# A change to a kernel

A Trainium2 kernel in raw Bass. Each change is traced through the code before it is run; then its result is given, and at the end why.

## The inputs

From the reference program:

~~~python
D_MODEL = 1024
BATCH = 1
SEQ = 512
DEPTH = 2
CHUNK = 64
Q_BLOCK = 128
A_WIDTH = D_MODEL // 2
CONV_WIDTH = 31
B_WIDTH = D_MODEL // 2
LRU_BLOCKS = 8
LRU_BLOCK_DIM = B_WIDTH // LRU_BLOCKS
LRU_CONV_WIDTH = 4
LRU_C = 8.0
IN_WIDTH = 2 * A_WIDTH + 2 * B_WIDTH
DIFF_HEADS = D_MODEL // 128
DIFF_HEAD_DIM = 64
DIFF_V_DIM = 2 * DIFF_HEAD_DIM
QK_WIDTH = DIFF_HEADS * 2 * DIFF_HEAD_DIM
V_WIDTH = DIFF_HEADS * DIFF_V_DIM
ROPE_THETA = 10000.0
D_FF = ((8 * D_MODEL // 3 + 255) // 256) * 256
LN_EPS = 1e-5
DN_ALPHA = (2 * DEPTH) ** 0.25
DN_BETA = (8 * DEPTH) ** -0.25
N_EVEN = (DEPTH + 1) // 2
N_ODD = DEPTH // 2
NEG_INF = -1e30
HEAD_DIM = 64
H_SB = 4
H_FOX = 4
H_MLA = 4
H_DIL = 4
N_HEADS_OUT = H_SB + H_FOX + H_MLA + H_DIL
D_MIX = N_HEADS_OUT * HEAD_DIM
MLA_Q_LORA = 256
MLA_KV_LORA = 128
MLA_NOPE = 64
MLA_ROPE = 32
MLA_V = HEAD_DIM
DIL_BRANCHES = ((128, 1), (512, 4), (2048, 16))
N_BR = len(DIL_BRANCHES)
N_SB = 3 * H_SB * HEAD_DIM
N_GROUPS = 4
TOP_K = 2
def setup_inputs(seed=0):
    out = dict(first_inputs(seed))
    for name, value in second_inputs(seed + 1).items():
        if name != "x":
            out[name + "_2"] = value
    return out
def setup_inputs(seed=0):
    import zlib
    import numpy as np
    out = dict(_drawn_inputs(seed))
    spreads = {}
    factors = {'even_b_in': 3.58,
     'even_conv_b': 4.077,
     'even_cnorm_g': 5.371,
     'even_cnorm_b': 6.999,
     'even_lru_conv_b': 3.647,
     'even_b_a': 42.303,
     'even_b_x': 33.098,
     'odd_subln_g': 5.683,
     'b_forget_2': 8.0,
     'g_cq_2': 8.0,
     'g_ckv_2': 5.064,
     'g_head_2': 3.994,
     'b_group_2': 23.966,
     'b_expert_2': 8.0}
    for name, (base, spread) in spreads.items():
        noise = np.random.default_rng([zlib.crc32(name.encode()), seed]).standard_normal(out[name].shape)
        drawn = base * np.exp(spread * noise) if base else spread * noise
        out[name] = __import__('jax').numpy.asarray(drawn.astype(out[name].dtype))
    for name, factor in factors.items():
        out[name] = (out[name] * factor).astype(out[name].dtype)
    return out
~~~

## The kernel

This version passes the check below. Parts that the changes do not touch are left out, as marked.

~~~python
from contextlib import ExitStack, contextmanager
import numpy as np
# ... lines 3 to 8 stand in the diff
AX = mybir.AxisListType
P = 128
T = 512
D = 1024
DT = D // P
QB = T // P
DEPTH = 2
FF = 2816
FT = FF // P
AT = 4
CONV = 31
LCONV = 4
HEADS1 = 8
ALPHA = (2 * DEPTH) ** 0.25
# ... lines 23 to 26 left out
EXPERTS = 16
# ... lines 28 to 34 stand in the diff
DIL_K, SB_K, FOX_K = 12, 18, 20
DIL_V, SB_V, FOX_V = 22, 28, 30
CKV, MISC = 32, 33
W_IN2_GROUPS = 9
MLA_Q, MLA_KV, FOX_C = 0, 12, 22
HID, GATE = 0, 4
ROPE0, ROPE1 = 64, 96
M_BAND, M_TRI, M_MOD4, M_MOD16, M_CHUNK, M_STRICT, M_KEEP = 0, 128, 256, 768, 1280, 1408, 1536
M_COLS = 1664
C_ID, C_ONE, C_HALF, C_ROT, C_ROTM = 0, 128, 256, 384, 512
# ... lines 45 to 51 left out
def columns(table):
    at, out = 0, {}
# ... lines 54 to 59 left out
class Counts:
    def __init__(self, eng):
        self.eng, self.n, self.turns = eng, {}, []
    def of(self, event, scale=1, more=0):
        total = self.n.get(event, 0) * scale + more
        for reg, per in self.turns:
            if per.get(event):
                total = reg * (per[event] * scale) + total
        return total
    def add(self, event, k=1):
        self.n[event] = self.n.get(event, 0) + k
    @contextmanager
    def loop(self, turns, per):
        before = dict(self.n)
        with self.eng.Fori(0, turns) as i:
            self.turns.append((i, per))
            yield i
            self.turns.pop()
        for event in self.n:
            assert self.n[event] - before.get(event, 0) in (0, per.get(event, 0)), (event, self.n, before, per)
        self.n = {e: before.get(e, 0) + turns * per.get(e, 0) for e in {**self.n, **per}}
def steps_of(kind):
    plan = []
    for qb in range(QB):
        if kind == "dil":
            lo = max(qb - 1, 0)
# ... lines 86 to 90 left out
        else:
            rows = {"sb": 64, "fox": 66, "mla": 96}[kind]
# ... lines 93 to 99 left out
def t_turns(kind):
    values = 3 if kind == "dil" else 1
    return 2 * (values + sum(-(-len(blocks_of(kind, s)) // 4) for s in steps_of(kind)))
PAIR = {"steps": 2 * QB}
STAGED = {"dil": 9, "diff": 3, "sb": 3, "fox": 7, "mla": 4}
def build(nc, a, out):
    es = ExitStack()
    with es:
        def sb(name, *shape, dt=F32):
            return es.enter_context(nc.sbuf_tensor("sb_" + name, list(shape), dt))
# ... lines 110 to 132 stand in the diff
        rec = shared[:, :, :].rearrange("p a t -> p (a t)")[:, 0:AT * 520].rearrange("p (j t) -> p j t", t=520)
# ... lines 134 to 137 left out
        ps = es.enter_context(nc.psum_tensor("ps", [P, 8, T], F32))
# ... lines 139 to 144 stand in the diff
        layer_in = sem("layer_in")
        gates_in = sem("gates_in")
        sg_ready = sem("sg_ready")
        norm_sum = sem("norm_sum")
        norm_dev = sem("norm_dev")
        norm_sq = sem("norm_sq")
        norm_var = sem("norm_var")
        norm_inv = sem("norm_inv")
        norm_rstd = sem("norm_rstd")
        norm_out = sem("norm_out")
        rot_full = [sem(f"rot_full{b}") for b in range(2)]
        rot_free = [sem(f"rot_free{b}") for b in range(2)]
        staged = [sem(f"staged{b}") for b in range(2)]
        scored = sem("scored")
        kept = sem("kept")
        max_ready = sem("max_ready")
        exp_done = sem("exp_done")
        p_ready = sem("p_ready")
        o_full = sem("o_full")
        o_free = sem("o_free")
        t_full = sem("t_full")
        t_free = sem("t_free")
        fox_rows = sem("fox_rows")
        kept_gate = sem("kept_gate")
        route_in = sem("route_in")
        route_exp = sem("route_exp")
        spread_in = sem("spread_in")
        spread_full = [sem(f"spread_full{b}") for b in range(2)]
        spread_free = [sem(f"spread_free{b}") for b in range(2)]
        out_done = sem("out_done")
        ENGINES = 3
        def settle(e):
            e.sem_inc(settled, 1)
        def phase_wait(e, c):
            e.wait_ge(phase_done, c.of("phase", ENGINES))
            settle(e)
        def phase(e, c):
            e.drain()
            e.sem_inc(phase_done, 1)
            c.add("phase")
            phase_wait(e, c)
# ... lines 186 to 213 stand in the diff
                    m = e.matmul(ps[:, 4, :], avg, data(j), start=j == 0, stop=j == n - 1)
# ... lines 215 to 225 left out
        def norm_dve(e, c, data, n, width, eps, centred=False, each=False, scaled=None):
# ... lines 227 to 232 left out
            for g in range(n if each else 1):
# ... lines 234 to 243 left out
                for j in [g] if each else range(n):
                    if scaled:
                        e.scalar_tensor_tensor(data(j), data(j), scaled(j), row, ALU.mult, ALU.mult)
                    else:
                        e.tensor_tensor(data(j), data(j), row, ALU.mult).then_inc(norm_out, 1)
# ... lines 249 to 264 left out
        def x_tile(j):
            return x[:, j, :]
        def o_tile(j):
            return o[:, j, :]
        def affine(params, gain, shift):
            def final(e, j, src):
                e.activation(x[:, j, :], src(j), ACT.Identity, bias=params[:, shift + j:shift + j + 1],
                             scale=params[:, gain + j:gain + j + 1])
# ... lines 273 to 443 left out
        def attend_dve(e, c, kind, pairs, o_first):
# ... lines 445 to 450 left out
            with c.loop(pairs, per_turn(kind)) as i:
                for what, t in order(kind):
# ... lines 453 to 471 left out
                    elif what == "head":
# ... lines 473 to 479 left out
                        for s, seg in enumerate(segs):
                            col = 4 + s if kind == "dil" else s
# ... lines 482 to 600 left out
        def spread_pe(e, c):
            for k in range(EXPERTS):
                e.wait_ge(spread_in, c.of("spread", 2, k + 1))
                e.wait_ge(spread_free[k % 2], c.of("spread", 1, k // 2 + 1))
# ... lines 605 to 609 left out
        def spread_act(e, c):
            for k in range(EXPERTS):
                e.wait_ge(spread_full[k % 2], c.of("spread", 1, k // 2 + 1))
                e.copy(big[:, GATE + k, :], ps[:, 1 + k % 2, :]).then_inc(spread_free[k % 2], 1)
            c.add("spread", EXPERTS // 2)
        block = es.enter_context(nc.Block())
# ... lines 616 to 622 stand in the diff
        def _(e):
            c = Counts(e)
            def load(dst, src, s):
# ... lines 626 to 632 stand in the diff
            load(masks[:, :], a["masks"], const_in)
# ... lines 634 to 646 left out
            with c.loop(LAYERS2, LAYER) as l:
# ... lines 648 to 660 left out
                e.wait_ge(fox_rows, c.of("fox", 8 * 16, 8 * 16))
# ... lines 662 to 668 left out
                load_tiles(e, c, 2, lambda i, b: a["w_out2"][l, i * RING + b], DT * P)
# ... lines 670 to 682 stand in the diff
            phase_wait(e, c)
            load(out, x[:, :, :], out_done)
            e.wait_ge(out_done, 16)
        @block.tensor
# ... lines 687 to 706 stand in the diff
                for g in range(2):
                    m = e.matmul(ps[:, 4 * g + j, :], gates_w[:, AT * g + j, :], big[:, 12 + j, :], start=True, stop=True)
                m.then_inc(sg_ready, 1)
# ... lines 710 to 720 stand in the diff
            attend_pe(e, c, "diff", HEADS1 // 2)
# ... lines 722 to 728 stand in the diff
            with c.loop(LAYERS2, LAYER) as l:
# ... lines 730 to 736 stand in the diff
# ... lines 737 to 739 left out
# ... lines 740 to 747 stand in the diff
# ... lines 748 to 751 left out
# ... lines 752 to 783 stand in the diff
                ln(o_tile)
        @block.scalar
        def _(e):
            c = Counts(e)
            e.sem_inc(exp_done, SETS)
            def ln(data, params, gain, shift):
                f = affine(params, gain, shift)
                norm_act(e, c, data, DT, centred=True, final=lambda e, j: f(e, j, data))
# ... lines 792 to 810 stand in the diff
            e.activation(small[:, 8:12], p1[:, COL1["lam"]:COL1["lam"] + AT], ACT.Abs)
            e.drain()
# ... lines 813 to 825 stand in the diff
            for j in range(AT):
# ... lines 827 to 835 left out
            norm_act(e, c, lambda j: big[:, 8 + j, :], AT, centred=True,
# ... lines 837 to 848 stand in the diff
            attend_act(e, c, "diff", HEADS1 // 2)
# ... lines 850 to 871 stand in the diff
# ... lines 872 to 881 left out
                e.activation(g, g, ACT.Ln, bias=1.0).then_inc(kept_gate, 1)
# ... lines 883 to 886 left out
                for b in (0, 2):
                    take_one(b, big[:, MLA_KV + b, :])
                c.add("group")
                phase(e, c)
                phase(e, c)
                attend_act(e, c, "mla", 2)
                attend_act(e, c, "fox", 2)
                attend_act(e, c, "sb", 2)
# ... lines 895 to 915 stand in the diff
        def _(e):
            c = Counts(e)
            def ln(data):
                norm_dve(e, c, data, DT, D, LN_EPS, centred=True)
# ... lines 920 to 950 stand in the diff
            def taps(src, width, weights, bias, dst):
                for j in range(AT):
                    e.tensor_scalar(dst(j), src(j, 0), col(weights, j), col(bias, j), ALU.mult, ALU.add)
                for k in range(1, width):
                    e.drain()
                    for j in range(AT):
                        e.scalar_tensor_tensor(dst(j), src(j, k), col(weights, AT * k + j), dst(j), ALU.mult, ALU.add)
# ... lines 958 to 972 stand in the diff
# ... lines 973 to 1000 left out
            for j in range(AT):
                e.tensor_tensor_scan(root[:, j, :], h[:, j, :], gi[:, j, :], 0.0, ALU.mult, ALU.add)
# ... lines 1003 to 1013 stand in the diff
            attend_dve(e, c, "diff", HEADS1 // 2, 0)
# ... lines 1015 to 1035 stand in the diff
                phase(e, c)
# ... lines 1037 to 1043 left out
                e.wait_ge(kept_gate, c.of("fox", 1, 1))
# ... lines 1045 to 1049 left out
                e.memset(big[64:65, FOX_C, :], 1.0)
# ... lines 1051 to 1059 stand in the diff
                rope_dve(e, c, 2, cosm, sinm, lambda i, b: i * 2 + (MLA_Q + b))
# ... lines 1061 to 1065 left out
                phase(e, c)
# ... lines 1067 to 1093 stand in the diff
    r = np.zeros((P, P), np.float32)
    for start, width in rows:
        half = width // 2
# ... lines 1097 to 1100 left out
def constants():
# ... lines 1102 to 1127 left out
    tabs[ROPE0:ROPE1, 2, :], tabs[ROPE0:ROPE1, 3, :] = np.tile(cos, (2, 1)), np.tile(sin, (2, 1))
    return masks, consts, tabs
def by_tile(w, cols=P):
    *lead, k, n = w.shape
    m = len(lead)
# ... lines 1133 to 1138 stand in the diff
    return np.ascontiguousarray(np.concatenate(parts, axis=1))
def lay_out(i):
# ... lines 1141 to 1144 left out
    b_in = g["even_b_in"][0].reshape(16, P)[order].reshape(-1)
    gates = np.zeros((P, 2 * AT, P), np.float32)
# ... lines 1147 to 1158 left out
    at = {"sb": 0, "fox": 768, "f": 1536, "cq": 1540, "ckv": 1796, "kr": 1924, "dil": 1956}
# ... lines 1160 to 1176 left out
    return {
# ... lines 1178 to 1184 stand in the diff
    }
# ... lines 1186 to 1196 left out
~~~

## The check

Each version is built for the chip and then run in the instruction-level simulator with its race detector on. The run must end, and the outputs must be finite and agree with the reference within bounds. A version can fail by a data race, a semaphore race, a deadlock, NaN or inf, wrong values, a read of memory that it has not written, or a refusal by the build. The simulator fills memory that was never written with NaN and refuses most reads of bytes that still belong to an earlier tile.

## Change 1, to the kernel above

~~~diff
--- before.py
+++ after.py
@@ -3,6 +3,7 @@
 import concourse.bass as bass
 from concourse import mybir
 F32 = mybir.dt.float32
+F32R = mybir.dt.float32r
 U32 = mybir.dt.uint32
 ALU = mybir.AluOpType
 ACT = mybir.ActivationFunctionType
@@ -28,7 +29,7 @@
 GROUPS = 4
 ET = 4
 RING = 4
-SLOT = FT * P
+SLOT = FT * P // 2
 BIG = 34
 LAYERS2 = 2
 DIL_Q, SB_Q, FOX_Q, CQ = 0, 6, 8, 10
@@ -110,23 +111,39 @@
         def sem(name):
             return es.enter_context(nc.semaphore(name))
         x = sb("x", P, DT, T)
-        o = sb("o", P, DT, T)
-        big = sb("big", P, BIG, T)
-        shared = sb("shared", P, 10, T)
         ring = sb("ring", P, RING, SLOT)
+        w_hi = sb("w_hi", P, 2, SLOT, dt=F32R)
+        w_lo = sb("w_lo", P, 2, SLOT, dt=F32R)
         tabs = sb("tabs", P, 4, T)
         masks = sb("masks", P, M_COLS)
         consts = sb("consts", P, C_COLS)
         p1 = sb("p1", P, NP1)
         p2 = sb("p2", P, NP2)
-        probs = sb("probs", P, 2, 1280)
-        probs_t = sb("probs_t", P, 10, P)
-        scan = sb("scan", P, T)
-        vtok = sb("vtok", P, 1024)
         stat = sb("stat", P, 2, 16)
         small = sb("small", P, 40)
         route = sb("route", P, QB, 96)
         picks = sb("picks", P, QB, 8, dt=U32)
+        arena = es.enter_context(nc.sbuf_tensor("arena", [P, 2560 + 1280 + 512 + 1024 + (BIG + 10 + DT) * T], F32))
+        base = nc.sbuf_base - 4 * arena.shape[1]
+        def at(name, offset, *shape, dt=F32):
+            return nc.alloc_sbuf_tensor_at("at_" + name, list(shape), dt, offset=base + 4 * offset)
+        probs = at("probs", 0, P, 2, 1280)
+        probs_t = at("probs_t", 2560, P, 10, P)
+        scan = at("scan", 3840, P, T)
+        vtok = at("vtok", 4352, P, 1024)
+        big_at = 5376
+        big = at("big", big_at, P, BIG, T)
+        shared_at = big_at + BIG * T
+        shared = at("shared", shared_at, P, 10, T)
+        o_at = shared_at + 10 * T
+        o = at("o", o_at, P, DT, T)
+        h_hi = at("h_hi", 0, P, FT, T, dt=F32R)
+        h_lo = at("h_lo", FT * T, P, FT, T, dt=F32R)
+        h_raw = shared[:, 0:2, :]
+        high = (at("high_hi", shared_at + 2 * T, P, DT, T, dt=F32R), at("high_lo", o_at, P, DT, T, dt=F32R))
+        low = (at("low_hi", big_at + 16 * T, P, DT, T, dt=F32R), at("low_lo", big_at + 24 * T, P, DT, T, dt=F32R))
+        eh_hi = at("eh_hi", shared_at + 2 * T, P, ET, T, dt=F32R)
+        eh_lo = at("eh_lo", shared_at + 6 * T, P, ET, T, dt=F32R)
         sq = shared
         st_q, st_k, st_v = shared[:, 0:3, :], shared[:, 3:6, :], shared[:, 6:9, :]
         u_buf = o[:, :, :].rearrange("p a t -> p (a t)")[:, 0:AT * 544].rearrange("p (j t) -> p j t", t=544)
@@ -139,6 +156,11 @@
         w_full = [sem(f"w_full{b}") for b in range(RING)]
         tile_done = [sem(f"tile_done{b}") for b in range(RING)]
         bank_free = [sem(f"bank_free{b}") for b in range(RING)]
+        hi_done = [sem(f"hi_done{b}") for b in range(RING)]
+        slot_split = [sem(f"slot_split{b}") for b in range(RING)]
+        act_hi = sem("act_hi")
+        act_split = sem("act_split")
+        hid_done = sem("hid_done")
         phase_done = sem("phase_done")
         const_in = sem("const_in")
         settled = sem("settled")
@@ -186,28 +208,118 @@
         def load_tiles(e, c, groups, srcs, width):
             with c.loop(groups, {"group": 1}) as i:
                 for b in range(RING):
-                    e.wait_ge(tile_done[b], c.of("group", 1, 1))
+                    e.wait_ge(slot_split[b], c.of("group", 1, 1))
                     src = srcs(i, b)
                     e.dma_start(ring[:, b, 0:width], src).then_inc(w_full[b], 16)
                 c.add("group")
-        def mul_tiles(e, c, groups, kt, rhs, rows=P):
+        def split_act(e, c, width, b, ahead):
+            e.wait_ge(w_full[b], c.of("group", 16, 16 + 16 * ahead))
+            e.activation(w_hi[:, b % 2, 0:width], ring[:, b, 0:width], ACT.Copy).then_inc(hi_done[b], 1)
+        def split_dve(e, c, width, b, ahead):
+            e.wait_ge(hi_done[b], c.of("group", 1, 1 + ahead))
+            e.tensor_tensor(w_lo[:, b % 2, 0:width], ring[:, b, 0:width], w_hi[:, b % 2, 0:width].bitcast(F32),
+                            ALU.subtract).then_inc(slot_split[b], 1)
+        def take_tiles(e, c, groups, split, width, take, start=True, end=True, loop=True):
+            def group(i, last):
+                for b in range(RING):
+                    e.wait_ge(tile_done[b], c.of("group", 1, 2))
+                    m = take(i, b)
+                    if m is not None:
+                        m.then_inc(bank_free[b], 1)
+                    if b < 2 or not last:
+                        split(e, c, width, (b + 2) % RING, b // 2)
+                c.add("group")
+            if start:
+                for b in range(2):
+                    split(e, c, width, b, 0)
+            turns = groups - 1 if end else groups
+            if turns > 1 and loop:
+                with c.loop(turns, {"group": 1}) as i:
+                    group(i, False)
+            else:
+                for i in range(turns):
+                    group(i, False)
+            if end:
+                group(groups - 1, True)
+        def hidden_tiles(e, c, split, take):
+            for b in range(2):
+                split(e, c, DT * P, b, 0)
+            def group(i, last):
+                for b in range(RING):
+                    e.wait_ge(tile_done[b], c.of("group", 1, 2))
+                    m = take(i, b)
+                    if m is not None:
+                        m.then_inc(bank_free[b], 1)
+                    if b < 2 or not last:
+                        split(e, c, DT * P, (b + 2) % RING, b // 2)
+                c.add("group")
+            with c.loop(FT // 2 - 1, {"group": 1, "hidden": 2}) as i:
+                group(i, False)
+            group(FT // 2 - 1, True)
+        def expert_tiles(e, c, split, take):
+            def group(k, g, last):
+                width = DT * P if g < 2 else ET * P
+                ahead = DT * P if g in (0, 3) else ET * P
+                for b in range(RING):
+                    e.wait_ge(tile_done[b], c.of("group", 1, 2))
+                    m = take(k, g, b)
+                    if m is not None:
+                        m.then_inc(bank_free[b], 1)
+                    if b < 2:
+                        split(e, c, width, b + 2, 0)
+                    elif not last:
+                        split(e, c, ahead, b - 2, 1)
+                c.add("group")
+            for b in range(2):
+                split(e, c, DT * P, b, 0)
+            with c.loop(EXPERTS - 1, {"group": 4, "hidden": ET}) as k:
+                for g in range(4):
+                    group(k, g, False)
+            for g in range(4):
+                group(EXPERTS - 1, g, g == 3)
+        def mul3(e, out_, k, cols, b, rhs_hi, rhs_lo, start, stop):
+            hi, lo = w_hi[:, b % 2, k * cols:(k + 1) * cols], w_lo[:, b % 2, k * cols:(k + 1) * cols]
+            e.matmul(out_, hi, rhs_hi, start=start, stop=False)
+            e.matmul(out_, hi, rhs_lo, start=False, stop=False)
+            return e.matmul(out_, lo, rhs_hi, start=False, stop=stop)
+        def mul_tiles(e, c, groups, halves):
             with c.loop(groups, {"group": 1}) as i:
                 for b in range(RING):
-                    e.wait_ge(w_full[b], c.of("group", 16, 16))
+                    e.wait_ge(slot_split[b], c.of("group", 1, 2))
                     e.wait_ge(bank_free[b], c.of("group", 1, 1))
-                    for k in range(kt):
-                        m = e.matmul(ps[0:rows, b, :], ring[:, b, k * rows:(k + 1) * rows], rhs(k),
-                                     start=k == 0, stop=k == kt - 1)
+                    for k in range(DT):
+                        m = mul3(e, ps[:, b, :], k, P, b, halves[0][:, k, :], halves[1][:, k, :], k == 0, k == DT - 1)
                     m.then_inc(tile_done[b], 1)
                 c.add("group")
-        def take_tiles(e, c, groups, take):
-            with c.loop(groups, {"group": 1}) as i:
-                for b in range(RING):
-                    e.wait_ge(tile_done[b], c.of("group", 1, 2))
-                    take(i, b).then_inc(bank_free[b], 1)
-                c.add("group")
-        def skip_tiles(c, groups):
-            c.add("group", groups)
+        def halve_act(e, c, halves, src):
+            for j in range(DT):
+                e.activation(halves[0][:, j, :], src(j), ACT.Copy).then_inc(act_hi, 1)
+        def halve_dve(e, c, halves, src):
+            for j in range(DT):
+                e.wait_ge(act_hi, c.of("halves", 1, j + 1))
+                e.tensor_tensor(halves[1][:, j, :], src(j), halves[0][:, j, :].bitcast(F32), ALU.subtract)\
+                    .then_inc(act_split, 1)
+            c.add("halves", DT)
+        def halve_pe(e, c):
+            e.wait_ge(act_split, c.of("halves", 1, DT))
+            settle(e)
+            c.add("halves", DT)
+        def silu_act(e, c, b, j):
+            e.wait_ge(hid_done, c.of("hidden", 1, 1))
+            c.add("hidden")
+            return e.activation(h_raw[:, j % 2, :], ps[:, b, :], ACT.Silu)
+        def hidden_dve(e, c, b, j, hi, lo, gate=None):
+            e.wait_ge(bank_free[b - 1], c.of("group", 1, 2))
+            c.add("hidden")
+            h = h_raw[:, j % 2, :]
+            e.tensor_tensor(h, h, ps[:, b, :], ALU.mult).then_inc(bank_free[b], 1)
+            e.drain()
+            if gate is not None:
+                e.tensor_tensor(h, h, gate, ALU.mult)
+                e.drain()
+            e.tensor_copy(hi, h)
+            e.drain()
+            e.tensor_tensor(lo, h, hi.bitcast(F32), ALU.subtract).then_inc(hid_done, 1)
         def norm_pe(e, c, data, n, avg, centred=False, each=False):
             if centred:
                 for j in range(n):
@@ -616,7 +728,7 @@
         LAYER = {"group": W_IN2_GROUPS + 2 + 2 + 4 * EXPERTS, "phase": 14, "layer": 1, "rope": 6 + 3, "steps": 2 * 8 * 4,
                  "routes": 1, "spread": EXPERTS // 2, "norm_sum": 2, "norm_dev": 2 * DT, "norm_out": 2 * DT,
                  "norm_sq": 3 * DT + 3, "norm_inv": 4 + DT, "norm_var": 4 + DT, "norm_rstd": 4 + DT, "fox": 1,
-                 "kept": 16, "turns": 2 * sum(t_turns(k) for k in ("dil", "mla", "fox", "sb")),
+                 "halves": 3 * DT, "hidden": EXPERTS * ET, "kept": 16, "turns": 2 * sum(t_turns(k) for k in ("dil", "mla", "fox", "sb")),
                  "st0": 2 * sum(STAGED[k] for k in ("dil", "mla", "fox", "sb")),
                  "st1": 2 * sum(STAGED[k] for k in ("dil", "mla", "fox", "sb"))}
         @block.sync
@@ -626,7 +738,7 @@
                 e.dma_start(dst, src).then_inc(s, 16)
             def feed_forward(layer):
                 load_tiles(e, c, FT // 2, lambda i, b: a["w_up" if b % 2 else "w_gate"][layer, i * 2 + b // 2], DT * P)
-                load_tiles(e, c, 2, lambda i, b: a["w_down"][layer, i * RING + b], FT * P)
+                load_tiles(e, c, 4, lambda i, b: a["w_down"][layer, i * RING + b], SLOT)
             load(x[:, :, :], a["x"], const_in)
             load(p1[:, :], a["p1"], const_in)
             load(consts[:, :], a["consts"], const_in)
@@ -670,13 +782,13 @@
                 with c.loop(EXPERTS, {"group": 4}) as k:
                     for half in range(2):
                         for b in range(RING):
-                            e.wait_ge(tile_done[b], c.of("group", 1, 1))
+                            e.wait_ge(slot_split[b], c.of("group", 1, 1))
                             e.dma_start(ring[:, b, 0:DT * P], a["w3" if b % 2 else "w1"][l, k, 2 * half + b // 2])\
                                 .then_inc(w_full[b], 16)
                         c.add("group")
                     for half in range(2):
                         for b in range(RING):
-                            e.wait_ge(tile_done[b], c.of("group", 1, 1))
+                            e.wait_ge(slot_split[b], c.of("group", 1, 1))
                             e.dma_start(ring[:, b, 0:ET * P], a["w2"][l, k, RING * half + b]).then_inc(w_full[b], 16)
                         c.add("group")
                 c.add("phase", 8)
@@ -687,20 +799,34 @@
         def _(e):
             c = Counts(e)
             e.sem_inc(scored, LEAD)
-            for s in (*tile_done, *bank_free, *rot_free, *spread_free, t_free, o_free):
+            for s in (*tile_done, *slot_split, *bank_free, *rot_free, *spread_free, t_free, o_free):
                 e.sem_inc(s, 1)
+            e.sem_inc(hid_done, 2)
             e.sem_inc(o_full, SETS)
             def ln(data):
                 norm_pe(e, c, data, DT, ones, centred=True)
                 phase(e, c)
             def feed_forward():
-                mul_tiles(e, c, FT // 2, DT, x_tile)
-                phase(e, c)
-                mul_tiles(e, c, 2, FT, lambda k: big[:, k, :])
+                halve_pe(e, c)
+                mul_tiles(e, c, FT // 2, high)
+                c.add("hidden", FT)
+                phase(e, c)
+                with c.loop(4, {"group": 1}) as i:
+                    for b in range(RING):
+                        e.wait_ge(slot_split[b], c.of("group", 1, 2))
+                        if b % 2 == 0:
+                            e.wait_ge(bank_free[b + 1], c.of("group", 1, 1))
+                        for k in range(FT // 2):
+                            kt = b % 2 * (FT // 2) + k
+                            m = mul3(e, ps[:, b - b % 2, :], k, P, b, h_hi[:, kt, :], h_lo[:, kt, :],
+                                     kt == 0, kt == FT - 1)
+                        m.then_inc(tile_done[b], 1)
+                    c.add("group")
                 phase(e, c)
                 ln(x_tile)
             e.wait_ge(const_in, 6 * 16)
-            mul_tiles(e, c, 4, DT, x_tile)
+            halve_pe(e, c)
+            mul_tiles(e, c, 4, low)
             phase(e, c)
             phase(e, c)
             for j in range(AT):
@@ -710,11 +836,13 @@
             phase(e, c)
             norm_pe(e, c, lambda j: big[:, 8 + j, :], AT, ones, centred=True)
             phase(e, c)
-            mul_tiles(e, c, 2, DT, lambda k: big[:, 8 + k, :])
+            halve_pe(e, c)
+            mul_tiles(e, c, 2, low)
             phase(e, c)
             ln(x_tile)
             feed_forward()
-            mul_tiles(e, c, 6, DT, x_tile)
+            halve_pe(e, c)
+            mul_tiles(e, c, 6, high)
             phase(e, c)
             rope_pe(e, c, HEADS1, consts[:, C_ROT:C_ROT + P], lambda i, b: i * 2 + b)
             phase(e, c)
@@ -722,7 +850,8 @@
             phase(e, c)
             norm_pe(e, c, o_tile, HEADS1, ones, each=True)
             phase(e, c)
-            mul_tiles(e, c, 2, DT, o_tile)
+            halve_pe(e, c)
+            mul_tiles(e, c, 2, low)
             phase(e, c)
             ln(x_tile)
             feed_forward()
@@ -730,7 +859,8 @@
                 e.wait_ge(layer_in, c.of("layer", 16, 16))
                 settle(e)
                 c.add("layer")
-                mul_tiles(e, c, W_IN2_GROUPS, DT, x_tile)
+                halve_pe(e, c)
+                mul_tiles(e, c, W_IN2_GROUPS, high)
                 phase(e, c)
                 for first in (DIL_Q, DIL_K):
                     rope_pe(e, c, 3, consts[:, C_ROT:C_ROT + P], lambda i, b: i * 2 + (first + b))
@@ -740,8 +870,15 @@
                 norm_pe(e, c, lambda j: big[:, CQ + j, :], 2, ones)
                 norm_pe(e, c, lambda j: big[:, CKV + j, :], 1, ones)
                 phase(e, c)
-                mul_tiles(e, c, 1, 2, lambda k: big[:, CQ + k, :], rows=ROPE1)
-                mul_tiles(e, c, 1, 1, lambda k: big[:, CKV + k, :])
+                for kt, first, rows in ((2, CQ, ROPE1), (1, CKV, P)):
+                    for b in range(RING):
+                        e.wait_ge(w_full[b], c.of("group", 16, 16))
+                        e.wait_ge(bank_free[b], c.of("group", 1, 1))
+                        for k in range(kt):
+                            m = e.matmul(ps[0:rows, b, :], ring[:, b, k * rows:(k + 1) * rows], big[:, first + k, :],
+                                         start=k == 0, stop=k == kt - 1)
+                        m.then_inc(tile_done[b], 1)
+                    c.add("group")
                 phase(e, c)
                 rope_pe(e, c, 2, consts[:, C_ROTM:C_ROTM + P], lambda i, b: i * 2 + (MLA_Q + b))
                 rope_pe(e, c, 1, consts[:, C_ROTM:C_ROTM + P], lambda i, b: MISC if b == 0 else MLA_Q + 4)
@@ -752,32 +889,34 @@
                 phase(e, c)
                 norm_pe(e, c, o_tile, DT, half1, each=True)
                 phase(e, c)
-                mul_tiles(e, c, 2, DT, o_tile)
+                halve_pe(e, c)
+                mul_tiles(e, c, 2, low)
                 phase(e, c)
                 ln(x_tile)
                 route_pe(e)
                 phase(e, c)
                 spread_pe(e, c)
                 phase(e, c)
-                with c.loop(EXPERTS, {"group": 4}) as k:
+                halve_pe(e, c)
+                with c.loop(EXPERTS, {"group": 4, "hidden": ET}) as k:
                     for half in range(2):
                         for b in range(RING):
-                            e.wait_ge(w_full[b], c.of("group", 16, 16))
+                            e.wait_ge(slot_split[b], c.of("group", 1, 2))
                             e.wait_ge(bank_free[b], c.of("group", 1, 1))
                             for kt in range(DT):
-                                m = e.matmul(ps[:, b, :], ring[:, b, kt * P:(kt + 1) * P], x[:, kt, :],
-                                             start=kt == 0, stop=kt == DT - 1)
+                                m = mul3(e, ps[:, b, :], kt, P, b, low[0][:, kt, :], low[1][:, kt, :],
+                                         kt == 0, kt == DT - 1)
                             m.then_inc(tile_done[b], 1)
                         c.add("group")
-                    for b in (1, 3):
-                        e.wait_ge(bank_free[b], c.of("group", 1, 1))
+                    e.wait_ge(hid_done, c.of("hidden", 1, 2 + ET))
+                    c.add("hidden", ET)
                     for half in range(2):
                         for b in range(RING):
-                            e.wait_ge(w_full[b], c.of("group", 16, 16))
+                            e.wait_ge(slot_split[b], c.of("group", 1, 2))
                             e.wait_ge(bank_free[b], c.of("group", 1, 1))
                             for kt in range(ET):
-                                m = e.matmul(ps[:, b, :], ring[:, b, kt * P:(kt + 1) * P], big[:, HID + kt, :],
-                                             start=kt == 0, stop=kt == ET - 1)
+                                m = mul3(e, ps[:, b, :], kt, P, b, eh_hi[:, kt, :], eh_lo[:, kt, :],
+                                         kt == 0, kt == ET - 1)
                             m.then_inc(tile_done[b], 1)
                         c.add("group")
                 phase(e, c)
@@ -792,19 +931,28 @@
                 phase(e, c)
             def col(name, j=0):
                 return p1[:, COL1[name] + j:COL1[name] + j + 1]
-            def take(turns, dst, scale=1.0, banks=(0, 2), func=ACT.Copy):
-                with c.loop(turns, {"group": 1}) as i:
-                    for b in banks:
-                        e.wait_ge(tile_done[b], c.of("group", 1, 2))
-                        e.activation(dst(i, b), ps[:, b, :], func, scale=scale).then_inc(bank_free[b], 1)
-                    c.add("group")
+            def copies(dst, scale=1.0):
+                def take(i, b):
+                    if b % 2 == 0:
+                        return e.activation(dst(i, b), ps[:, b, :], ACT.Copy, scale=scale)
+                return take
+            def nothing(i, b):
+                return None
             def take_one(b, dst, scale=1.0):
                 e.wait_ge(tile_done[b], c.of("group", 1, 2))
                 e.activation(dst, ps[0:dst.shape[0], b, :], ACT.Copy, scale=scale).then_inc(bank_free[b], 1)
+            def out_product(src):
+                halve_act(e, c, low, src)
+                take_tiles(e, c, 2, split_act, DT * P, nothing)
+                phase(e, c)
             def feed_forward(layer):
-                take(FT // 2, lambda i, b: big[:, i * 2 + b // 2, :], func=ACT.Silu)
-                phase(e, c)
-                c.add("group", 2)
+                halve_act(e, c, high, x_tile)
+                def take(i, b):
+                    if b % 2 == 0:
+                        return silu_act(e, c, b, b // 2)
+                hidden_tiles(e, c, split_act, take)
+                phase(e, c)
+                take_tiles(e, c, 4, split_act, SLOT, nothing)
                 phase(e, c)
                 ln(x_tile, p1, COL1[f"fg{layer}"], COL1[f"fb{layer}"])
             e.wait_ge(const_in, 6 * 16)
@@ -813,13 +961,13 @@
             e.activation(small[:, 12:16], small[:, 8:12], ACT.Exp, scale=-1.0)
             e.drain()
             e.activation(small[:, 16:20], small[:, 12:16], ACT.Ln, bias=1.0)
-            for j in range(AT):
-                e.wait_ge(tile_done[0], c.of("group", 1, 2))
-                e.activation(big[:, j, :], ps[:, 0, :], ACT.Sigmoid, bias=col("b_in", 4 * j)).then_inc(bank_free[0], 1)
-                e.wait_ge(tile_done[2], c.of("group", 1, 2))
-                e.activation(big[:, 4 + j, :], ps[:, 2, :], ACT.Gelu_apprx_tanh, bias=col("b_in", 4 * j + 2))\
-                    .then_inc(bank_free[2], 1)
-                c.add("group")
+            halve_act(e, c, low, x_tile)
+            def gates(j, b):
+                if b == 0:
+                    return e.activation(big[:, j, :], ps[:, 0, :], ACT.Sigmoid, bias=col("b_in", 4 * j))
+                if b == 2:
+                    return e.activation(big[:, 4 + j, :], ps[:, 2, :], ACT.Gelu_apprx_tanh, bias=col("b_in", 4 * j + 2))
+            take_tiles(e, c, 4, split_act, DT * P, gates, loop=False)
             phase(e, c)
             phase(e, c)
             e.activation(small[:, 20:22], small[:, 2:4], ACT.Exp)
@@ -837,12 +985,12 @@
                      final=lambda e, j: e.activation(big[:, 8 + j, :], big[:, 8 + j, :], ACT.Silu, bias=col("cn_b", j),
                                                      scale=col("cn_g", j)))
             phase(e, c)
-            c.add("group", 2)
-            phase(e, c)
+            out_product(lambda j: big[:, 8 + j, :])
             ln(x_tile, p1, COL1["mg0"], COL1["mb0"])
             feed_forward(0)
-            take(2, lambda i, b: big[:, i * RING + b, :], 0.125)
-            take(4, lambda i, b: big[:, i * RING + (8 + b), :])
+            halve_act(e, c, high, x_tile)
+            take_tiles(e, c, 2, split_act, DT * P, copies(lambda i, b: big[:, i * RING + b, :], 0.125), end=False)
+            take_tiles(e, c, 4, split_act, DT * P, copies(lambda i, b: big[:, i * RING + (8 + b), :]), start=False)
             phase(e, c)
             c.add("rope", HEADS1)
             phase(e, c)
@@ -850,22 +998,22 @@
             phase(e, c)
             norm_act(e, c, o_tile, HEADS1, each=True)
             phase(e, c)
-            c.add("group", 2)
-            phase(e, c)
+            out_product(o_tile)
             ln(x_tile, p1, COL1["mg1"], COL1["mb1"])
             feed_forward(1)
             with c.loop(LAYERS2, LAYER) as l:
                 e.wait_ge(layer_in, c.of("layer", 16, 16))
                 settle(e)
                 c.add("layer")
-                take(2, lambda i, b: big[:, i * RING + b, :], 0.125)
-                take_one(0, big[:, FOX_Q, :], 0.125)
-                take_one(2, big[:, CQ, :])
-                c.add("group")
-                take(5, lambda i, b: big[:, i * RING + (DIL_K + b), :])
-                take_one(0, big[:, CKV, :])
-                take_one(2, o[:, 0, :])
-                c.add("group")
+                halve_act(e, c, high, x_tile)
+                w = DT * P
+                take_tiles(e, c, 2, split_act, w, copies(lambda i, b: big[:, i * RING + b, :], 0.125), end=False)
+                take_tiles(e, c, 1, split_act, w, lambda i, b: copies(
+                    lambda i, b: big[:, FOX_Q + b, :], 1.0 if b == 2 else 0.125)(i, b), start=False, end=False)
+                take_tiles(e, c, 5, split_act, w, copies(lambda i, b: big[:, i * RING + (DIL_K + b), :]),
+                           start=False, end=False)
+                take_tiles(e, c, 1, split_act, w, copies(lambda i, b: big[:, CKV, :] if b == 0 else probs[:, 0, 0:T]),
+                           start=False)
                 phase(e, c)
                 phase(e, c)
                 attend_act(e, c, "dil", 2)
@@ -895,21 +1043,17 @@
                 phase(e, c)
                 norm_act(e, c, o_tile, DT, each=True)
                 phase(e, c)
-                c.add("group", 2)
-                phase(e, c)
+                out_product(o_tile)
                 ln(x_tile, p2, COL2["ln1_g"], COL2["ln1_b"])
                 phase(e, c)
                 route_act(e, c)
                 spread_act(e, c)
                 phase(e, c)
-                with c.loop(EXPERTS, {"group": 4}) as k:
-                    for half in range(2):
-                        for b in (0, 2):
-                            e.wait_ge(tile_done[b], c.of("group", 1, 2))
-                            e.activation(big[:, HID + 2 * half + b // 2, :], ps[:, b, :], ACT.Silu)\
-                                .then_inc(bank_free[b], 1)
-                        c.add("group")
-                    c.add("group", 2)
+                halve_act(e, c, low, x_tile)
+                def take(k, g, b):
+                    if g < 2 and b % 2 == 0:
+                        return silu_act(e, c, b, b // 2)
+                expert_tiles(e, c, split_act, take)
                 phase(e, c)
                 ln(o_tile, p2, COL2["ln2_g"], COL2["ln2_b"])
         @block.vector
@@ -920,31 +1064,34 @@
                 phase(e, c)
             def col(name, j=0):
                 return p1[:, COL1[name] + j:COL1[name] + j + 1]
-            def add_to_x():
-                with c.loop(2, {"group": 1}) as i:
-                    for b in range(RING):
-                        e.wait_ge(tile_done[b], c.of("group", 1, 2))
-                        e.scalar_tensor_tensor(x[:, i * RING + b, :], x[:, i * RING + b, :], ALPHA, ps[:, b, :],
-                                               ALU.mult, ALU.add).then_inc(bank_free[b], 1)
-                    c.add("group")
+            def out_product(src):
+                def take(i, b):
+                    xt = x[:, i * RING + b, :]
+                    return e.scalar_tensor_tensor(xt, xt, ALPHA, ps[:, b, :], ALU.mult, ALU.add)
+                halve_dve(e, c, low, src)
+                take_tiles(e, c, 2, split_dve, DT * P, take)
                 phase(e, c)
             def feed_forward():
-                with c.loop(FT // 2, {"group": 1}) as i:
-                    for b in (1, 3):
-                        e.wait_ge(tile_done[b], c.of("group", 1, 2))
-                        e.wait_ge(bank_free[b - 1], c.of("group", 1, 2))
-                        h = big[:, i * 2 + b // 2, :]
-                        e.tensor_tensor(h, h, ps[:, b, :], ALU.mult).then_inc(bank_free[b], 1)
-                    c.add("group")
-                phase(e, c)
-                add_to_x()
+                def hidden(i, b):
+                    if b % 2:
+                        j = i * 2 + b // 2
+                        hidden_dve(e, c, b, b // 2, h_hi[:, j, :], h_lo[:, j, :])
+                def take(i, b):
+                    if b % 2:
+                        xt = x[:, i * 2 + b // 2, :]
+                        e.sem_inc(bank_free[b - 1], 1)
+                        return e.scalar_tensor_tensor(xt, xt, ALPHA, ps[:, b - 1, :], ALU.mult, ALU.add)
+                halve_dve(e, c, high, x_tile)
+                hidden_tiles(e, c, split_dve, hidden)
+                phase(e, c)
+                take_tiles(e, c, 4, split_dve, SLOT, take)
+                phase(e, c)
                 ln(x_tile)
-            def take(turns, dst, scale=1.0):
-                with c.loop(turns, {"group": 1}) as i:
-                    for b in (1, 3):
-                        e.wait_ge(tile_done[b], c.of("group", 1, 2))
-                        e.tensor_scalar(dst(i, b), ps[:, b, :], scale, None, ALU.mult).then_inc(bank_free[b], 1)
-                    c.add("group")
+            def copies(dst, scale=1.0):
+                def take(i, b):
+                    if b % 2:
+                        return e.tensor_scalar(dst(i, b), ps[:, b, :], scale, None, ALU.mult)
+                return take
             def take_one(b, dst, scale=1.0):
                 e.wait_ge(tile_done[b], c.of("group", 1, 2))
                 e.tensor_scalar(dst, ps[:, b, :], scale, None, ALU.mult).then_inc(bank_free[b], 1)
@@ -958,15 +1105,16 @@
             e.wait_ge(const_in, 6 * 16)
             e.memset(u_buf[:, :, 0:CONV - 1], 0.0)
             e.memset(rec[:, :, 0:LCONV - 1], 0.0)
-            for j in range(AT):
-                e.wait_ge(tile_done[1], c.of("group", 1, 2))
-                e.wait_ge(bank_free[0], c.of("group", 1, 2))
-                e.scalar_tensor_tensor(u_buf[:, j, CONV - 1:CONV - 1 + T], ps[:, 1, :], col("b_in", 4 * j + 1),
-                                       big[:, j, :], ALU.add, ALU.mult).then_inc(bank_free[1], 1)
-                e.wait_ge(tile_done[3], c.of("group", 1, 2))
-                e.tensor_scalar(rec[:, j, LCONV - 1:LCONV - 1 + T], ps[:, 3, :], col("b_in", 4 * j + 3), None, ALU.add)\
-                    .then_inc(bank_free[3], 1)
-                c.add("group")
+            halve_dve(e, c, low, x_tile)
+            def mixer_in(j, b):
+                if b == 1:
+                    e.wait_ge(bank_free[0], c.of("group", 1, 2))
+                    return e.scalar_tensor_tensor(u_buf[:, j, CONV - 1:CONV - 1 + T], ps[:, 1, :],
+                                                  col("b_in", 4 * j + 1), big[:, j, :], ALU.add, ALU.mult)
+                if b == 3:
+                    return e.tensor_scalar(rec[:, j, LCONV - 1:LCONV - 1 + T], ps[:, 3, :], col("b_in", 4 * j + 3),
+                                           None, ALU.add)
+            take_tiles(e, c, 4, split_dve, DT * P, mixer_in, loop=False)
             phase(e, c)
             taps(lambda j, k: rec[:, j, k:k + T], LCONV, "lconv_w", "lconv_b", lambda j: big[:, 12 + j, :])
             e.tensor_scalar(small[:, 24:28], p1[:, COL1["lam"]:COL1["lam"] + AT], -1.0, 0.0, ALU.mult, ALU.max)
@@ -1003,11 +1151,12 @@
             e.drain()
             e.tensor_tensor(big[:, 12:16, :], root, big[:, 4:8, :], ALU.mult)
             phase(e, c)
-            add_to_x()
+            out_product(lambda j: big[:, 8 + j, :])
             ln(x_tile)
             feed_forward()
-            take(2, lambda i, b: big[:, i * RING + b, :], 0.125)
-            take(4, lambda i, b: big[:, i * RING + (8 + b), :])
+            halve_dve(e, c, high, x_tile)
+            take_tiles(e, c, 2, split_dve, DT * P, copies(lambda i, b: big[:, i * RING + b, :], 0.125), end=False)
+            take_tiles(e, c, 4, split_dve, DT * P, copies(lambda i, b: big[:, i * RING + (8 + b), :]), start=False)
             phase(e, c)
             rope_dve(e, c, HEADS1, tabs[:, 0, :], tabs[:, 1, :], lambda i, b: i * 2 + b)
             phase(e, c)
@@ -1015,21 +1164,22 @@
             phase(e, c)
             norm_dve(e, c, o_tile, HEADS1, P, LN_EPS, each=True, scaled=lambda j: small[:, 5:6])
             phase(e, c)
-            add_to_x()
+            out_product(o_tile)
             ln(x_tile)
             feed_forward()
             with c.loop(LAYERS2, LAYER) as l:
                 e.wait_ge(layer_in, c.of("layer", 16, 16))
                 settle(e)
                 c.add("layer")
-                take(2, lambda i, b: big[:, i * RING + b, :], 0.125)
-                take_one(1, big[:, FOX_Q + 1, :], 0.125)
-                take_one(3, big[:, CQ + 1, :])
-                c.add("group")
-                take(5, lambda i, b: big[:, i * RING + (DIL_K + b), :])
-                take_one(1, big[:, MISC, :])
-                take_one(3, o[:, 1, :])
-                c.add("group")
+                halve_dve(e, c, high, x_tile)
+                w = DT * P
+                take_tiles(e, c, 2, split_dve, w, copies(lambda i, b: big[:, i * RING + b, :], 0.125), end=False)
+                take_tiles(e, c, 1, split_dve, w, lambda i, b: copies(
+                    lambda i, b: big[:, FOX_Q + b, :], 1.0 if b == 3 else 0.125)(i, b), start=False, end=False)
+                take_tiles(e, c, 5, split_dve, w, copies(lambda i, b: big[:, i * RING + (DIL_K + b), :]),
+                           start=False, end=False)
+                take_tiles(e, c, 1, split_dve, w, copies(lambda i, b: big[:, MISC, :] if b == 1 else probs[:, 1, 0:T]),
+                           start=False)
                 phase(e, c)
                 for first in (DIL_Q, DIL_K):
                     rope_dve(e, c, 3, tabs[:, 0, :], tabs[:, 1, :], lambda i, b: i * 2 + (first + b))
@@ -1051,9 +1201,16 @@
                 e.drain()
                 e.tensor_scalar(g[:, T:2 * T], f[:, T:2 * T], -1.0, None, ALU.mult)
                 phase(e, c)
+                for b in range(RING):
+                    e.wait_ge(tile_done[b], c.of("group", 1, 2))
+                    e.sem_inc(slot_split[b], 1)
                 c.add("group")
-                for b in (1, 3):
-                    take_one(b, big[:, MLA_KV + b, :])
+                for b in range(RING):
+                    if b % 2:
+                        take_one(b, big[:, MLA_KV + b, :])
+                    else:
+                        e.wait_ge(tile_done[b], c.of("group", 1, 2))
+                    e.sem_inc(slot_split[b], 1)
                 c.add("group")
                 phase(e, c)
                 cosm, sinm = tabs[:, 2, :], tabs[:, 3, :]
@@ -1067,27 +1224,20 @@
                 norm_dve(e, c, o_tile, DT, 64, RMS_EPS, each=True,
                          scaled=lambda j: p2[:, COL2["g_head"] + j:COL2["g_head"] + j + 1])
                 phase(e, c)
-                add_to_x()
+                out_product(o_tile)
                 ln(x_tile)
                 phase(e, c)
                 route_dve(e, c)
                 phase(e, c)
-                with c.loop(EXPERTS, {"group": 4}) as k:
-                    for half in range(2):
-                        for b in (1, 3):
-                            e.wait_ge(tile_done[b], c.of("group", 1, 2))
-                            e.wait_ge(bank_free[b - 1], c.of("group", 1, 2))
-                            h = big[:, HID + 2 * half + b // 2, :]
-                            e.tensor_tensor(h, h, big[:, k + GATE, :], ALU.mult)
-                            e.drain()
-                            e.tensor_tensor(h, h, ps[:, b, :], ALU.mult).then_inc(bank_free[b], 1)
-                        c.add("group")
-                    for half in range(2):
-                        for b in range(RING):
-                            e.wait_ge(tile_done[b], c.of("group", 1, 2))
-                            y = o[:, RING * half + b, :]
-                            e.tensor_tensor(y, y, ps[:, b, :], ALU.add).then_inc(bank_free[b], 1)
-                        c.add("group")
+                halve_dve(e, c, low, x_tile)
+                def take(k, g, b):
+                    if g >= 2:
+                        y = o[:, RING * (g - 2) + b, :]
+                        return e.tensor_tensor(y, y, ps[:, b, :], ALU.add)
+                    if b % 2:
+                        j = 2 * g + b // 2
+                        hidden_dve(e, c, b, b // 2, eh_hi[:, j, :], eh_lo[:, j, :], big[:, k + GATE, :])
+                expert_tiles(e, c, split_dve, take)
                 phase(e, c)
                 ln(o_tile)
 def rotation(rows):
@@ -1133,6 +1283,10 @@
     w = w.reshape(*lead, k // P, P, n // cols, cols)
     w = np.transpose(w, (*range(m), m + 2, m + 1, m, m + 3))
     return np.ascontiguousarray(w).reshape(*lead, n // cols, P, (k // P) * cols)
+def by_half(w):
+    *lead, tiles, p, n = w.shape
+    w = np.moveaxis(w.reshape(*lead, tiles, p, 2, n // 2), -2, -3)
+    return np.ascontiguousarray(w).reshape(*lead, 2 * tiles, p, n // 2)
 def by_column(v):
     return v.reshape(-1, P).T
 def pack(parts):
@@ -1178,7 +1332,7 @@
         "x": np.ascontiguousarray(g["x"][0].T.reshape(DT, P, T).transpose(1, 0, 2)),
         "p1": p1, "p2": p2, "consts": consts, "masks": masks, "tabs": tabs, "gates": gates,
         "w_in": np.ascontiguousarray(w_in), "w_out": by_tile(g["even_w_out"][0]),
-        "w_gate": by_tile(g["ffn_w_gate"]), "w_up": by_tile(g["ffn_w_up"]), "w_down": by_tile(g["ffn_w_down"]),
+        "w_gate": by_tile(g["ffn_w_gate"]), "w_up": by_tile(g["ffn_w_up"]), "w_down": by_half(by_tile(g["ffn_w_down"])),
         "w_qkv": by_tile(g["odd_w_qkv"][0]), "w_out1": by_tile(g["odd_w_out"][0]),
         "w_in2": by_tile(w_in2), "w_uq": by_tile(g["w_uq_2"], ROPE1), "w_ukv": by_tile(g["w_ukv_2"]),
         "w_out2": by_tile(g["w_out_2"]), "w1": by_tile(g["w1_2"]), "w3": by_tile(g["w3_2"]), "w2": by_tile(g["w2_2"]),
~~~

### Trace

1. The diff in order.
 - A `F32R` dtype is added. `SLOT` is halved from 2816 to 1408 words.
 - The SBUF layout gains `w_hi`, `w_lo` (2 slots each) and an `arena` holding `probs`, `probs_t`, `scan`, `vtok`, `big`, `shared`, `o` and overlays `h_hi`, `h_lo`, `high`, `low`, `eh_hi`, `eh_lo`.
 - New semaphores: `hi_done[4]`, `slot_split[4]`, `act_hi`, `act_split`, `hid_done`.
 - Ring DMAs wait on `slot_split` instead of `tile_done`. New helpers split weights (ACT high part, DVE low part), split activations, and run three matmuls per k tile.
 - `LAYER` gains `halves` 24 and `hidden` 64. `w_down` becomes 4 groups of half tiles.
 - PE, ACT and DVE streams are rewritten for the projections, the feed-forward and the experts.
 - The two MLA groups (`w_uq`, `w_ukv`) stay plain fp32 from `ring`; DVE adds `slot_split` increments there.
 - `by_half` lays out `w_down`.

2. Space. Before, the touched tensors took 16384 (x) + 16384 (o) + 69632 (big) + 20480 (shared) + 45056 (ring) + 10240 + 5120 + 2048 + 4096 = 189440 B. After: x 16384, ring 22528, `w_hi` 11264, `w_lo` 11264, arena 32000 words = 128000 B. The sum is again 189440 B, so growth is zero.

3. Overlays in words. `h_hi` is 0..11264, `h_lo` 11264..22528; `big` is 5376..22784, `shared` 22784..27904, `o` 27904..32000. `high_hi` is 23808..27904, `high_lo` 27904..32000, and `h_raw` is 22784..23808. Do the feed-forward's inputs collide with its outputs? No pair of `h_hi`, `h_lo`, `high_hi`, `high_lo` and `h_raw` meets. `low` covers `big` tiles 16..31, while `out_product` reads tiles 8..15 or `o`, also disjoint.

4. Ring protocol, first group. `slot_split[b]` starts at 1, the DMA waits for 1, and `w_full[b]` reaches 16. ACT writes `w_hi[b % 2]` and `hi_done[b]` becomes 1; DVE waits for `c.of("group", 1, 1)` = 1, writes `w_lo`, and `slot_split[b]` becomes 2. PE waits for group + 2 = 2. Could slot 2 overwrite `w_hi[0]` while slot 0 multiplies? Both engines pass `e.wait_ge(tile_done[b], c.of("group", 1, 2))` for b = 0 before `split(..., (b + 2) % RING, b // 2)`. For b = 2 the split is slot 0 of the next group, ahead 1: `w_full` wait 32, `hi_done` wait 2. The last group stops after b = 1, so n groups give exactly n splits per slot. `start=False` and `end=False` chain without loss.

5. Hidden tiles. `hid_done` starts at 2. Before silu n ACT waits for n + 1, so n - 1 products are complete, which covers the reuse of `h_raw[:, j % 2]`. DVE reads that tile after `bank_free[b - 1]` has reached group + 2, incremented by the silu. The loop adds 2 `hidden` per group on both engines, matching its table.

6. Down projection. Slots 0 and 1 accumulate into bank 0, 2 and 3 into bank 2. `e.sem_inc(bank_free[b - 1], 1)` stands before the DVE read of bank b - 1. Can PE overwrite the bank early? At even b PE also waits for `bank_free[b + 1]`, incremented by the reading instruction itself, so that line holds PE back. The 4 groups agree in DMA, PE, ACT and DVE, and x tile `i * 2 + b // 2` covers 0..7.

7. Activation halves. DVE waits `act_hi` ≥ count + j + 1; PE waits for `act_split` at count + 8. A layer has three such splits (in, out, experts), giving 24 as declared.

8. `W_IN2`: groups 2 + 1 + 5 + 1 = 9. Destinations are tiles 0..7, 8..11, 12..31, then 32, 33 and two spare tiles in `probs`. Scale is 1.0 for b = 2 and 3 of the third group, as before. By the `at` offsets, w_in2 ends at column 1956 + 768 = 2724, inside 34 tiles once padded in groups, so the spare tiles look like padding; the packing lines are left out.

9. MLA groups. Let G be the group count when the first layer of the dynamic loop starts. After `W_IN2` every per-slot event stands level: `hi_done[b]` = G + 9, `slot_split[b]` = G + 10. PE waits for `w_full` and reads `ring` directly. DVE waits for `tile_done`, then executes `e.sem_inc(slot_split[b], 1)` for both groups, so `slot_split[b]` becomes G + 12 and the DMA can proceed. DVE calls `c.add("group")` twice, giving G + 11.

10. Does anything lift `hi_done` over these two groups? Its only increment is in `split_act`: `.then_inc(hi_done[b], 1)`. The initial `sem_inc` list on PE names `tile_done`, `slot_split`, `bank_free` and others, not `hi_done`. ACT's MLA lines use `take_one` and `c.add("group")`, and `take_one` increments only `bank_free`. The left-out lines there are unchanged context, hence cannot name a semaphore the change introduces. So `hi_done[b]` remains G + 9.

11. The next split is in `out_product(o_tile)` of that layer. `w_full[0]` reaches 16 * (G + 12), ACT's wait for that value passes, and ACT writes `w_hi[:, 0]`, bringing `hi_done[0]` to G + 10. DVE runs `e.wait_ge(hi_done[b], c.of("group", 1, 1 + ahead))` with group G + 11 and ahead 0, so it needs G + 12. ACT does slot 1, then waits in `take_tiles` for `tile_done[0]` = G + 13. PE waits for `slot_split[0]` = G + 13, which only DVE's subtraction would post. DVE waits for `hi_done[0]`, which only ACT's next split of slot 0 would raise. The cycle closes on every schedule, two counts short.

12. Experts, later. `low` is `big` tiles 16..31, while `spread_act` writes `big[:, GATE + k, :]` with `GATE` 4 and 16 experts, tiles 4..19. `halve_act(e, c, low, x_tile)` would overwrite the gates of experts 12..15 in tiles 16..19, and `hidden_dve` would multiply by parts of x. That is a certain fault if reached, ordered by phases, but it lies after step 11's stop.

13. Remaining places. The expert loop counts 4 groups per turn on SP, PE, ACT and DVE, and `hidden` 4 per turn on PE, ACT and DVE, and PE's `hid_done` wait of 2 + ET matches. `eh_hi` and `eh_lo` lie in `shared` tiles 2..9, clear of `h_raw`, `low` and `o`. `by_half` splits k into 11 + 11 tiles, matching `kt`.

14. Ranking. The static part and `W_IN2` show no fault in the printed lines. The first certain failure is the `hi_done` shortfall at the output projection of the first dynamic-loop layer; the gate overwrite is certain but later. The forecast is a deadlock.

Verdict before the run: it deadlocks (chance of passing: 3 in 100).

### Result

The version deadlocked.

~~~text
DeadlockException: Deadlock detected!
simulate(): machine quiescent with 7 timeline(s) still parked — deadlock:
  Core 0: DVE waits for ACT, ACT waits for PE, PE waits for DVE.
  The program has branches, so an instruction said to be still to come may never run.
  Core 0: DVE is stuck at I-9789 (TensorTensor, kernel.py:220): hi_done0 (Sem112) is 54 and must be >= 56. ACT I-5632 (Activation, kernel.py:217) adds 1 on each pass of its loop, and ACT is stuck in that loop at I-6660; 13 more instructions would add to it.
  Core 0: ACT is stuck at I-6660 (EventSemaphore, just before kernel.py:217): tile_done0 (Sem104) is 56 and must be >= 57. PE I-2678 (Matmult, kernel.py:284) adds 1 on each pass of its loop, and PE is stuck in that loop at I-10612; 7 more instructions would add to it.
  Core 0: PE is stuck at I-10612 (FusedRegOps, just before kernel.py:282): slot_split0 (Sem116) is 56 and must be >= 57. DVE I-8422 (TensorTensor, kernel.py:220) adds 1 on each pass of its loop, and DVE is stuck in that loop at I-9789; 15 more instructions would add to it.
  Core 0: PL is stuck at I-10358 (EventSemaphore): barrier_Pool_Activation_PE_DVE_SP_gather (Sem96) is 0 and must be >= 4. SP I-10355 (Drain, just after kernel.py:738) would add 1, but comes 47 instructions after I-10470, where SP is stuck; 3 more instructions would add to it.
  ... the rest is left out
~~~

## Trying a fix

Steps 10 and 11 found this: `hi_done0` is 54 = G + 10 with G = 44, and DVE needs 56 = G + 12. DVE must raise `hi_done` for both MLA groups. Step 12's gate overwrite is mended too, with separate expert halves clear of tiles 4..19.

~~~diff
--- before.py
+++ after.py
@@ -143,4 +143,5 @@
         high = (at("high_hi", shared_at + 2 * T, P, DT, T, dt=F32R), at("high_lo", o_at, P, DT, T, dt=F32R))
         low = (at("low_hi", big_at + 16 * T, P, DT, T, dt=F32R), at("low_lo", big_at + 24 * T, P, DT, T, dt=F32R))
+        expert_in = (at("expert_hi", big_at + 20 * T, P, DT, T, dt=F32R), at("expert_lo", 0, P, DT, T, dt=F32R))
         eh_hi = at("eh_hi", shared_at + 2 * T, P, ET, T, dt=F32R)
         eh_lo = at("eh_lo", shared_at + 6 * T, P, ET, T, dt=F32R)
@@ -905,5 +906,5 @@
                             e.wait_ge(bank_free[b], c.of("group", 1, 1))
                             for kt in range(DT):
-                                m = mul3(e, ps[:, b, :], kt, P, b, low[0][:, kt, :], low[1][:, kt, :],
+                                m = mul3(e, ps[:, b, :], kt, P, b, expert_in[0][:, kt, :], expert_in[1][:, kt, :],
                                          kt == 0, kt == DT - 1)
                             m.then_inc(tile_done[b], 1)
@@ -1050,5 +1051,5 @@
                 spread_act(e, c)
                 phase(e, c)
-                halve_act(e, c, low, x_tile)
+                halve_act(e, c, expert_in, x_tile)
                 def take(k, g, b):
                     if g < 2 and b % 2 == 0:
@@ -1204,4 +1205,5 @@
                 for b in range(RING):
                     e.wait_ge(tile_done[b], c.of("group", 1, 2))
+                    e.sem_inc(hi_done[b], 1)
                     e.sem_inc(slot_split[b], 1)
                 c.add("group")
@@ -1211,4 +1213,5 @@
                     else:
                         e.wait_ge(tile_done[b], c.of("group", 1, 2))
+                    e.sem_inc(hi_done[b], 1)
                     e.sem_inc(slot_split[b], 1)
                 c.add("group")
@@ -1230,5 +1233,5 @@
                 route_dve(e, c)
                 phase(e, c)
-                halve_dve(e, c, low, x_tile)
+                halve_dve(e, c, expert_in, x_tile)
                 def take(k, g, b):
                     if g >= 2:
~~~

Two increments per slot bring `hi_done` level with the group count, and each follows DVE's own earlier waits, so no wait is passed early. The expert halves lie in `big` tiles 20..27 and in arena words 0..4096, which hold attention scratch, likely dead by then. The arena does not grow. The remaining risk is a fault in the routing or expert part that the deadlock hid, or a value bound; a pass is likely. Chance of passing: 84 in 100.

The patched version passed the check.

The run confirms that the patch as a whole passes, though not on a chip. It cures the count fault: `hi_done` rises once per slot in each MLA group, with no added wait and no part of the change given up. The gate hunks were not run alone, so the run does not prove them separately. Calling arena words 0..4096 attention scratch guessed in part at left-out lines, since the uses of `scan` are not printed.

## Why change 1 failed

The rule is the code's: a wait computed from a shared group count needs one increment per counted group, also from a group that skips the work which the semaphore reports. Before the change the two MLA groups ran through `mul_tiles`, which raised `tile_done` itself, so the DMA's waits kept level. A chip would be harmed too: the Trainium skill's page on debugging hangs names unsatisfiable semaphore waits as a cause of hangs (not run).

The trace in hindsight. Steps 10 and 11 decided it, and both hold. Step 8 rested on a guess: "1956 + 768 = 2724" takes a width for the `dil` columns that is not printed, and the packing lines are left out; the results do not settle that width. The printed tile constants speak against the number: `DIL_Q`, `DIL_K` and `DIL_V` each head six tiles, and `MISC` is tile 33, so the used columns reach past column 33 * 128 = 4224. That the tiles after 33 are spare does not depend on 2724. Step 12's overlap is real in the printed code: gates in tiles 4 to 19 meet `low` from tile 16. The patched version keeps the gates there and moves the experts' halves to `big` tiles 20 to 27 and arena words 0..4096. What the overlap would have done in the failing version was not run.

To carry over. When a new semaphore's waits are computed from an existing shared group counter, list every place that advances the counter and check that each also raises the new semaphore, especially groups that bypass the new path.
